# A change to a kernel

A Trainium2 kernel in raw Bass. Each change is traced through the code before it is run; then its result is given, and at the end why.

## The inputs

From the reference program:

~~~python
D_MODEL = 2048
BATCH = 1
SEQ = 256
DEPTH = 1
N_META = 16
GLA_HEADS = 4
GLA_KDIM = D_MODEL // 2
GLA_VDIM = D_MODEL
GLA_DK = GLA_KDIM // GLA_HEADS
GLA_DV = GLA_VDIM // GLA_HEADS
GLA_GATE_RANK = 16
GLA_GATE_TAU = 16.0
GLA_CHUNK = 64
MLA_HEADS = D_MODEL // 128
MLA_Q_LORA = D_MODEL // 4
MLA_KV_LORA = D_MODEL // 4
MLA_NOPE = 128
MLA_ROPE = 64
MLA_QK = MLA_NOPE + MLA_ROPE
MLA_V = 128
ROPE_THETA = 10000.0
Q_BLOCK = 128
FF_HIDDEN = -(-(8 * D_MODEL) // (3 * 256)) * 256
EPS = 1e-6
IN_SPLITS = (GLA_KDIM, GLA_KDIM, GLA_VDIM, GLA_VDIM, GLA_GATE_RANK,
             MLA_Q_LORA, MLA_KV_LORA, MLA_ROPE, D_MODEL, D_MODEL)
N_IN = sum(IN_SPLITS)
kernel_name = "hybrid_gla_mla_gated_block"
_drawn_inputs = setup_inputs
def setup_inputs(seed: int = 0) -> dict:
    key = jax.random.key(seed)
    ks = jax.random.split(key, 20)
    f32 = jnp.float32
    def nrm(k, shape, fan_in):
        return jax.random.normal(k, shape, f32) * (fan_in ** -0.5)
    def gain(k, shape):
        return 1.0 + 0.02 * jax.random.normal(k, shape, f32)
    return {
        "x": jax.random.normal(ks[0], (BATCH, SEQ, D_MODEL), f32),
        "meta_tokens": jax.random.normal(ks[1], (N_META, D_MODEL), f32),
        "norm1_g": gain(ks[2], (DEPTH, D_MODEL)),
        "w_in": nrm(ks[3], (DEPTH, D_MODEL, N_IN), D_MODEL),
        "gla_gate_w2": nrm(ks[4], (DEPTH, GLA_GATE_RANK, GLA_KDIM), GLA_GATE_RANK),
        "gla_gate_b": 0.1 * jax.random.normal(ks[5], (DEPTH, GLA_KDIM), f32),
        "gla_onorm_g": gain(ks[6], (DEPTH, GLA_DV)),
        "w_branch_a": nrm(ks[7], (DEPTH, GLA_VDIM, D_MODEL), GLA_VDIM),
        "q_a_norm_g": gain(ks[8], (DEPTH, MLA_Q_LORA)),
        "w_uq": nrm(ks[9], (DEPTH, MLA_Q_LORA, MLA_HEADS * MLA_QK), MLA_Q_LORA),
        "kv_a_norm_g": gain(ks[10], (DEPTH, MLA_KV_LORA)),
        "w_ukv": nrm(ks[11], (DEPTH, MLA_KV_LORA, MLA_HEADS * (MLA_NOPE + MLA_V)), MLA_KV_LORA),
        "q_norm_g": gain(ks[12], (DEPTH, MLA_QK)),
        "k_norm_g": gain(ks[13], (DEPTH, MLA_QK)),
        "w_branch_b": nrm(ks[14], (DEPTH, MLA_HEADS * MLA_V, D_MODEL), MLA_HEADS * MLA_V),
        "w_out": nrm(ks[15], (DEPTH, D_MODEL, D_MODEL), D_MODEL),
        "norm2_g": gain(ks[16], (DEPTH, D_MODEL)),
        "w_gate_up": nrm(ks[17], (DEPTH, D_MODEL, 2 * FF_HIDDEN), D_MODEL),
        "w_down": nrm(ks[18], (DEPTH, FF_HIDDEN, D_MODEL), FF_HIDDEN),
    }
def setup_inputs(seed=0):
    import zlib
    import numpy as np
    out = dict(_drawn_inputs(seed))
    spreads = {}
    factors = {'norm1_g': 3.769,
     'gla_gate_b': 3.622,
     'gla_onorm_g': 7.954,
     'q_a_norm_g': 8.0,
     'kv_a_norm_g': 8.0,
     'q_norm_g': 8.0,
     'k_norm_g': 8.0,
     'norm2_g': 13.071}
    for name, (base, spread) in spreads.items():
        noise = np.random.default_rng([zlib.crc32(name.encode()), seed]).standard_normal(out[name].shape)
        drawn = base * np.exp(spread * noise) if base else spread * noise
        out[name] = __import__('jax').numpy.asarray(drawn.astype(out[name].dtype))
    for name, factor in factors.items():
        out[name] = (out[name] * factor).astype(out[name].dtype)
    return out
~~~

## The kernel

This version passes the check below. Parts that the changes do not touch are left out, as marked.

~~~python
from contextlib import ExitStack
import numpy as np
import concourse.bass as bass
from concourse import mybir
F32 = mybir.dt.float32
F32R = mybir.dt.float32r
I32 = mybir.dt.int32
ACT = mybir.ActivationFunctionType
ALU = mybir.AluOpType
P = 128
D = 2048
META = 16
SEQ = 256
L = META + SEQ
KT = D // P
EPS = 1e-6
GLA_HEADS, DK, DV, RANK, TAU, CHUNK = 4, 256, 512, 16, 16.0, 64
HEADS, LORA, NOPE, ROPE, DVM = 16, 512, 128, 64, 128
QK = NOPE + ROPE
LT = LORA // P
FF = 5632
FT = FF // P
NEG = -1e30
LN_EXP = "natural_log_exp_and_others"
C_Q, C_K, C_V, C_R = 0, 1024, 2048, 4096
C_LR = 6144
C_CQ = C_LR + RANK
C_CKV = C_CQ + LORA
C_KR = C_CKV + LORA
C_ZA = C_KR + ROPE
C_ZB = C_ZA + D
PANEL = 2048
RAW, SPL = 4, 2
PAIRS = HEADS // 2
P_LAT = 1
P_MLA, N_MLA = P_LAT + 8, 4
P_GLA, N_GLA = P_MLA + N_MLA * PAIRS, 12
P_MRG, N_MRG = P_GLA + N_GLA * GLA_HEADS, 12
P_OUT, N_OUT = P_MRG + N_MRG * 4, 4
P_FF, N_FF = P_OUT + N_OUT * 4, 4
P_DN, N_DN = P_FF + N_FF * (FF // 256), 4
PANELS = P_DN + N_DN * (FT // 4)
G_1, G_2, G_O, G_QA, G_KVA, G_QN, G_QR, G_KN, G_KR, G_B, G_ALL = 0, 16, 32, 36, 40, 44, 45, 46, 47, 48, 56
TOK = ((0, META), (META, META + P), (META + P, L))
def wait(eng, sem, value):
    if isinstance(value, int) and value <= 0:
        return
    eng.wait_ge(sem, value)
class Chain:
    def __init__(self, eng, sem):
        self.eng, self.sem, self.total, self.base, self.k = eng, sem, 0, 0, 0
    def link(self, ins):
        self.k += 1
        ins.then_inc(self.sem, 1)
        self.eng.wait_ge(self.sem, self.base + self.k)
    def enter(self, turn, per):
        self.close()
        self.base, self.per = turn * per + self.total, per
    def leave(self, turns):
        assert self.k == self.per, (self.k, self.per)
        self.total += turns * self.per
        self.base, self.k = self.total, 0
    def close(self):
        self.total += self.k
        self.base, self.k = self.total, 0
def build(nc, x, meta, w_in, w2, w_a, w_uq, w_ukv, w_b, w_out, w_gu, w_dn, gains, consts, out):
    ctx = ExitStack()
    with ctx:
        def sem(name):
            return ctx.enter_context(nc.semaphore(name))
        BASE = 16512
        top = [0]
        def put(name, shape, dt=F32, at=None):
            size = -(-4 * int(np.prod(shape[1:])) // 32) * 32
            if at is None:
                at = top[0]
                top[0] += size
            return nc.alloc_sbuf_tensor_at(name, list(shape), dt, offset=BASE + at)
        raw = [put(f"raw{s}", [P, PANEL]) for s in range(RAW)]
# ... lines 80 to 83 left out
        gain = put("gain", [P, G_ALL])
# ... lines 85 to 98 left out
        lrT = put("lrT", [RANK, L])
        work = top[0]
        ckv_hi = put("ckv_hi", [P, LT, L], F32R)
        ckv_lo = put("ckv_lo", [P, LT, L], F32R)
        cq_hi = put("cq_hi", [P, LT, SEQ], F32R)
        cq_lo = put("cq_lo", [P, LT, SEQ], F32R)
# ... lines 105 to 107 left out
        qn = put("qn", [P, 2, SEQ])
        qr = put("qr", [P, SEQ])
        qrg = put("qrg", [P, SEQ])
        kn = put("kn", [P, 2, L])
        vm0 = put("vm0", [META, 2, DVM])
        vm = put("vm", [P, 2, 2, DVM])
# ... lines 114 to 135 left out
        kr = put("kr", [ROPE, L])
# ... lines 137 to 139 left out
        lat = put("lat", [P, 2, LT, L])
# ... lines 141 to 203 left out
        psum = ctx.enter_context(nc.psum_tensor("psum", [P, 8, 512], F32))
        def pair(b, n):
            return psum[:, b:b + 2, 0:n]
# ... lines 207 to 209 left out
        used = sem("used")
        act_own, dve_own, pool_own = sem("act_own"), sem("dve_own"), sem("pool_own")
        block = ctx.enter_context(nc.Block())
        def after(p0, per, i, j):
            return i * (2 * per) + 2 * (p0 + j + 1)
        def raw_value(p0, per, i, j):
            p = p0 + j
            return i * (16 * per // RAW) + 16 * (p // RAW + 1)
        def slot(p0, j, n):
            return (p0 + j) % n
        UQ_PARTS = ((0, NOPE, 0), (NOPE, QK, LT * 2 * NOPE))
        def uq_part(t, a, b, at, from_raw):
            if from_raw:
                return t[:, 0:LT * 2 * QK].rearrange("p (k h c) -> p k h c", k=LT, h=2)[:, :, :, a:b]
            return t[:, at:at + LT * 2 * (b - a)].rearrange("p (k h c) -> p k h c", k=LT, h=2)
        S = {}
        def s(name):
            if name not in S:
                S[name] = sem(name)
            return S[name]
        FREE = {"pe": ("norm_sums", "o_added", "p_turned"),
                "act": ("sr_out", "o_out", "ro_done"),
                "dve": ("x2_out0", "x2_out1", "af_done", "gated", "merged", "a_lo_done")}
        def free_at_start(eng, owner):
            for name in FREE[owner]:
                eng.sem_inc(s(name), 1)
        @block.sync
        def _(sp):
            def load(p0, per, i, j, dst, src):
                if p0 + j >= RAW:
                    sp.wait_ge(lo_done, after(p0, per, i, j) - 2 * RAW)
                sp.dma_start(dst, src).then_inc(raw_in[slot(p0, j, RAW)], 16)
            def wide(p0, per, i, j, w, row0, col0):
                dst = raw[slot(p0, j, RAW)][:, :].rearrange("p (k c) -> p k c", k=8)
                src = w[row0:row0 + 8 * P, :].rearrange("(k p) c -> p k c", p=P)[:, :, bass.ds(col0, 256)]
                load(p0, per, i, j, dst, src)
            sp.dma_start(ident[:, :], consts["ident"]).then_inc(s("ident_in"), 16)
            sp.dma_start(xm[:, :], meta).then_inc(s("xm_in"), 16)
            xv = x.rearrange("o (t p) d -> p (o t) d", p=P)
            for f in range(4):
                sp.dma_start(xn[:, :, f * 512:(f + 1) * 512], xv[:, :, f * 512:(f + 1) * 512]).then_inc(s(f"xn_in{f}"), 16)
            sp.dma_start(gain[:, :], gains).then_inc(s("gain_in"), 16)
            small = raw[0][:, 0:KT * (RANK + ROPE)].rearrange("p (k c) -> p k c", k=KT)
            wk = w_in.rearrange("(k p) c -> p k c", p=P)
            sp.dma_start(small[:, :, 0:RANK], wk[:, :, C_LR:C_LR + RANK]).then_inc(s("lr_in"), 16)
            sp.dma_start(small[:, :, RANK:], wk[:, :, C_KR:C_KR + ROPE]).then_inc(raw_in[0], 16)
            for j in range(3):
                wide(P_LAT, 8, 0, j, w_in, (j % 2) * 8 * P, C_CQ + 256 * (j // 2))
            for t, name in ((rot2, "rot2"), (dup, "dup"), (causal, "causal"), (cos2, "cos2"), (sin2, "sin2"),
                            (inchunk, "inchunk"), (keep, "keep")):
                sp.dma_start(t[:], consts[name]).then_inc(s(f"const_{name}"), 16)
            for j in range(3, 8):
                wide(P_LAT, 8, 0, j, w_in, (j % 2) * 8 * P, C_CQ + 256 * (j // 2))
            uq = w_uq.rearrange("(k p) c -> p k c", p=P)
            ukv = w_ukv.rearrange("(k p) c -> p k c", p=P)
            with sp.Fori(0, PAIRS) as i:
                uq_col, ukv_col = sp.snap(i * (2 * QK)), sp.snap(i * 512)
                load(P_MLA, N_MLA, i, 0, raw[slot(P_MLA, 0, RAW)][:, 0:LT * 2 * QK].rearrange("p (k c) -> p k c", k=LT),
                     uq[:, :, bass.ds(uq_col, 2 * QK)])
                load(P_MLA, N_MLA, i, 1, raw[slot(P_MLA, 1, RAW)][:, :].rearrange("p (k c) -> p k c", k=LT),
                     ukv[:, :, bass.ds(ukv_col, 512)])
                for kh in range(2):
                    wide(P_MLA, N_MLA, i, 2 + kh, w_in, kh * 8 * P, i * 256 + C_ZB)
            with sp.Fori(0, GLA_HEADS) as i:
                for j, col in enumerate((C_K, C_Q)):
                    for kh in range(2):
                        wide(P_GLA, N_GLA, i, 2 * j + kh, w_in, kh * 8 * P, i * DK + col)
                    if j == 0:
                        sp.wait_ge(s("om_out"), PAIRS)
                        sp.dma_start(w2h[:, :], w2[:, bass.ds(i * DK, DK)]).then_inc(s("w2_in"), 16)
                for b in range(2):
                    for kh in range(2):
# ... lines 282 to 292 left out
            with sp.Fori(0, 4) as i:
                for b in range(2):
                    for kh in range(2):
                        wide(P_OUT, N_OUT, i, 2 * b + kh, w_out, kh * 8 * P, i * 512 + 256 * b)
                    sp.wait_ge(used, after(P_MRG, N_MRG, 3, 11))
                    sp.wait_ge(used, after(P_OUT, N_OUT, i, 2 * b + 1) - 2 * N_OUT)
                    sp.dma_start(xs[:, b], xv[:, :, bass.ds(i * 512 + 256 * b, 256)]).then_inc(s(f"xs_in{b}"), 16)
            with sp.Fori(0, FF // 256) as i:
                for j in range(2):
# ... lines 302 to 309 left out
            for c in range(4):
                sp.wait_ge(s("yn_done"), 2 * (c + 1))
                sp.dma_start(ov[:, :, c * 512:(c + 1) * 512], yn[:, c % 2]).then_inc(s(f"out_done{c}"), 16)
            for c in range(4):
# ... lines 314 to 317 left out
            def mult(o, a):
                return nc.gpsimd.tensor_tensor(o, a, a, ALU.mult)
# ... lines 320 to 363 left out
        def _(act):
            own = Chain(act, act_own)
            free_at_start(act, "act")
            A = nc.scalar.activation
            def split(p0, per, i, j, n=PANEL, uq=False):
                if p0 + j >= PANELS and isinstance(i, int) and i == 0:
                    return
                act.wait_ge(raw_in[slot(p0, j, RAW)], raw_value(p0, per, i, j))
                hi, src = whi[slot(p0, j, SPL)], raw[slot(p0, j, RAW)]
                for half in range(2):
                    if p0 + j >= SPL:
                        act.wait_ge(used, after(p0, per, i, j) - 2 * SPL - 1 + half)
                    if uq:
                        part = UQ_PARTS[half]
                        A(uq_part(hi, *part, False), uq_part(src, *part, True), ACT.Copy).then_inc(hi_done, 1)
                    else:
                        cols = slice(half * n // 2, (half + 1) * n // 2)
                        A(hi[:, cols], src[:, cols], ACT.Copy).then_inc(hi_done, 1)
            def panel_over(p0, per, i, j, uq=False):
                split(p0, per, i, j + SPL, uq=uq)
                act.wait_ge(used, after(p0, per, i, j))
            def rstd(o, sums, n):
                own.link(A(o, sums, ACT.Ln, bias=EPS, scale=1.0 / n))
                return A(o, o, ACT.Exp, scale=-0.5)
# ... lines 388 to 398 left out
                if g == 5:
                    split(0, 1, 0, 1)
            panel_over(0, 1, 0, 0)
            A(lrT[:, :], psum[0:RANK, 0, 0:L], ACT.Copy).then_inc(s("lr_out"), 1)
            A(kr[:, :], psum[0:ROPE, 1, 0:L], ACT.Copy).then_inc(s("kr_out"), 1)
            for b in range(4):
                side, lo, n = (0, META, SEQ) if b < 2 else (1, 0, L)
                for kh in range(2):
                    panel_over(P_LAT, 8, 0, 2 * b + kh, uq=b == 3 and kh == 0)
                A(lat[:, side, 2 * (b % 2):2 * (b % 2) + 2, lo:L], pair(2 * (b % 2), n), ACT.Copy).then_inc(s("lat_out"), 1)
                if b % 2:
                    act.wait_ge(s("lat_sums"), side + 1)
                    rstd(rlat[:, side, lo:L], psum[:, 6 + side, 0:n], LORA).then_inc(s("rlat_done"), 1)
                    act.wait_ge(s("lat_done"), side + 1)
                    A((cq_hi if side == 0 else ckv_hi)[:, :, :], lat[:, side, :, lo:L], ACT.Copy).then_inc(s("lat_hi"), 1)
            def pt_out(i):
                act.wait_ge(s("p_turned"), i + 1)
                wait(act, s("pv_done"), i - 1)
                A(pt0[:, :, :], psum[0:META, 6:8, 0:SEQ], ACT.Copy)
                A(pt1[:, :, :], psum[:, 6:8, SEQ:2 * SEQ], ACT.Copy)
                A(pt2[:, :, :], psum[:, 4, 0:2 * P].rearrange("p (h q) -> p h q", h=2), ACT.Copy).then_inc(s("pt_out"), 1)
            def om_out(i):
                act.wait_ge(s("pv_done"), i)
                dst = o_mla[:, bass.ds(i * 2 - 2, 2), :]
                A(dst, psum[:, 7, :].rearrange("p (h q) -> p h q", h=2), ACT.Copy).then_inc(s("om_out"), 1)
            def mla_turn(i, first, last):
                panel_over(P_MLA, N_MLA, i, 0)
                A(qn[:, :, :], psum[:, 0, :].rearrange("p (h q) -> p h q", h=2), ACT.Copy).then_inc(s("qn_out"), 1)
                if not first:
                    pt_out(i)
                panel_over(P_MLA, N_MLA, i, 1)
                A(qr[:, :], psum[:, 1, 0:SEQ], ACT.Copy).then_inc(s("qr_out"), 1)
                A(qrg[:, :], psum[:, 1, 0:SEQ], ACT.Copy, scale=gain[:, G_QR:G_QR + 1]).then_inc(s("qrg_out"), 1)
                A(kn[:, :, :], pair(2, L), ACT.Copy).then_inc(s("kn_out"), 1)
                if not first:
                    om_out(i)
                A(vm0[:, :, :], psum[0:META, 1, SEQ:2 * SEQ].rearrange("p (h d) -> p h d", h=2), ACT.Copy)
                A(vm[:, :, :, :].rearrange("p t h d -> p (t h d)"), psum[:, 5, :], ACT.Copy).then_inc(s("vm_out"), 1)
                panel_over(P_MLA, N_MLA, i, 2, uq=not last)
                act.wait_ge(s("norm_sums"), i + 2)
                own.link(A(rq[:, :, :], psum[:, 4, :].rearrange("p (h q) -> p h q", h=2), ACT.Ln, bias=EPS, scale=1.0 / QK))
                A(rq[:, :, :], rq[:, :, :], ACT.Exp, scale=-0.5).then_inc(s("rq_done"), 1)
                A(rk[:, 0, :], psum[:, 1, 0:L], ACT.Ln, bias=EPS, scale=1.0 / QK)
                own.link(A(rk[:, 1, :], psum[:, 5, 0:L], ACT.Ln, bias=EPS, scale=1.0 / QK))
                A(rk[:, :, :], rk[:, :, :], ACT.Exp, scale=-0.5).then_inc(s("rk_done"), 1)
                panel_over(P_MLA, N_MLA, i, 3)
                A(zb[:, bass.ds(i * 2, 1), :], psum[:, 0:1, 0:SEQ], ACT.Copy)
                A(zb[:, bass.ds(i * 2 + 1, 1), :], psum[:, 6:7, 0:SEQ], ACT.Copy).then_inc(s("zb_out"), 1)
                act.wait_ge(s("nb_done"), i + 1)
                for h in range(2):
                    A(sc0[:, h, :], sc0[:, h, :], ACT.Exp, bias=nb[:, 2 * h:2 * h + 1], scale=QK ** -0.5,
                      accum_out=sm[:, 2 * h:2 * h + 1])
                    A(sc1[:, h, :], sc1[:, h, :], ACT.Exp, bias=nb[:, 2 * h + 1:2 * h + 2], scale=QK ** -0.5,
                      accum_out=sm[:, 2 * h + 1:2 * h + 2]).then_inc(s("p_exp"), 1)
# ... lines 453 to 487 left out
                def v_out(b):
                    act.wait_ge(s("v_turned"), i * 2 + (b + 1))
                    act.wait_ge(s("o_added"), i + 1)
                    c = slice(256 * b, 256 * b + 256)
                    A(va[:, :, c], psum[:, 4 + b, :].rearrange("p (t d) -> p t d", t=2), ACT.Copy)
                    A(va0[:, c], psum[0:META, 7, DK:2 * DK], ACT.Copy).then_inc(s("v_out"), 1)
# ... lines 494 to 516 left out
            def o_his(dst, src):
                for q in range(4):
                    A(dst[:, 4 * q:4 * q + 4, :], src[:, 4 * q:4 * q + 4, :], ACT.Copy).then_inc(s("o_hi"), 1)
# ... lines 520 to 579 left out
        def _(dve):
            own = Chain(dve, dve_own)
            V = nc.vector
            free_at_start(dve, "dve")
            def split(p0, per, i, j, n=PANEL, uq=False):
                k = slot(p0, j, SPL)
                lo, hi, src = wlo[k], whi[k], raw[slot(p0, j, RAW)]
                for half in range(2):
                    dve.wait_ge(hi_done, after(p0, per, i, j) - 1 + half)
                    if uq:
                        part = UQ_PARTS[half]
                        V.tensor_tensor(uq_part(lo, *part, False), uq_part(src, *part, True),
                                        uq_part(hi, *part, False).bitcast(F32), ALU.subtract).then_inc(lo_done, 1)
                    else:
                        cols = slice(half * n // 2, (half + 1) * n // 2)
                        V.tensor_tensor(lo[:, cols], src[:, cols], hi[:, cols].bitcast(F32), ALU.subtract).then_inc(lo_done, 1)
            def panel_over(p0, per, i, j, uq=False):
                split(p0, per, i, j + SPL, uq=uq)
                dve.wait_ge(used, after(p0, per, i, j))
            for f in range(KT):
                dve.wait_ge(s("xT_out"), f + 1)
# ... lines 601 to 617 left out
            panel_over(0, 1, 0, 0)
            dve.wait_ge(s("kr_out"), 1)
            V.tensor_tensor(krsq[:, :], kr[:, :], kr[:, :], ALU.mult).then_inc(s("kr_sq"), 1)
            V.tensor_scalar(krg[:, :], kr[:, :], gain[0:ROPE, G_KR:G_KR + 1], None, ALU.mult).then_inc(s("krg_done"), 1)
            for b in range(4):
                side, lo = (0, META) if b < 2 else (1, 0)
                for kh in range(2):
                    panel_over(P_LAT, 8, 0, 2 * b + kh, uq=b == 3 and kh == 0)
                if b == 0:
                    dve.wait_ge(s("kr_dup"), 1)
                    dve.wait_ge(s("const_cos2"), 16)
# ... lines 629 to 631 left out
                    V.tensor_tensor(krr[:, :], krc[:, :], krn[:, :], ALU.add).then_inc(s("krr_done"), 1)
                dve.wait_ge(s("lat_out"), b + 1)
                t = slice(2 * (b % 2), 2 * (b % 2) + 2)
                V.tensor_tensor(latsq[:, side, t, lo:L], lat[:, side, t, lo:L], lat[:, side, t, lo:L],
                                ALU.mult).then_inc(s("lat_sq"), 1)
                if b % 2:
                    dve.wait_ge(s("rlat_done"), side + 1)
                    g0 = G_QA if side == 0 else G_KVA
                    for k in range(LT):
                        last = V.scalar_tensor_tensor(lat[:, side, k, lo:L], lat[:, side, k, lo:L],
                                                      gain[:, g0 + k:g0 + k + 1], rlat[:, side, lo:L], ALU.mult, ALU.mult)
                    last.then_inc(s("lat_done"), 1)
                    dve.wait_ge(s("lat_hi"), side + 1)
                    hi, lw = (cq_hi, cq_lo) if side == 0 else (ckv_hi, ckv_lo)
                    V.tensor_tensor(lw[:, :, :], lat[:, side, :, lo:L], hi[:, :, :].bitcast(F32),
                                    ALU.subtract).then_inc(s("lat_lo"), 1)
            def half(h):
                return slice(ROPE * h, ROPE * h + ROPE)
            def mla_turn(i, last_one):
                panel_over(P_MLA, N_MLA, i, 0)
                panel_over(P_MLA, N_MLA, i, 1)
                panel_over(P_MLA, N_MLA, i, 2, uq=not last_one)
                dve.wait_ge(s("norm_sums"), i + 2)
                dve.wait_ge(s("qrg_out"), i + 1)
                V.tensor_tensor(qc[:, :], qrg[:, :], cos2[:, META:L], ALU.mult)
                own.link(V.tensor_tensor(qsn[:, :], sin2[:, META:L], psum[:, 7, 0:SEQ], ALU.mult))
                own.link(V.tensor_tensor(qc[:, :], qc[:, :], qsn[:, :], ALU.add))
                dve.wait_ge(s("rq_done"), i + 1)
                for h in range(2):
                    V.scalar_tensor_tensor(qs[:, h, :], qn[:, h, :], gain[:, G_QN:G_QN + 1], rq[:, h, :], ALU.mult, ALU.mult)
                    V.tensor_tensor(qrs[half(h), :], qc[half(h), :], rq[half(h), h, :], ALU.mult)
                dve.wait_ge(s("rk_done"), i + 1)
                for h in range(2):
                    V.scalar_tensor_tensor(ks[:, h, :], kn[:, h, :], gain[:, G_KN:G_KN + 1], rk[:, h, :], ALU.mult, ALU.mult)
                    last = V.tensor_tensor(krs[half(h), h, :], krr[half(h), :], rk[half(h), h, :], ALU.mult)
                last.then_inc(s("qk_done"), 1)
                panel_over(P_MLA, N_MLA, i, 3)
                dve.wait_ge(s("scores"), i + 1)
                dve.wait_ge(s("p_turned"), i + 1)
                dve.wait_ge(s("const_causal"), 16)
                V.memset(tick[:, :], 0.0)
                for h in range(2):
                    V.tensor_tensor_reduce(out=sc0[:, h, :], in0=psum[:, 4 + h, 0:META + P], in1=causal[:, P:L], scale=1.0,
                                           scalar=-3e38, op0=ALU.add, op1=ALU.max, accum_out=mx[:, 2 * h:2 * h + 1])
                    last = V.tensor_tensor_reduce(out=sc1[:, h, :], in0=psum[:, 4 + h, META + P:META + P + L], in1=causal[:, :],
                                                  scale=1.0, scalar=-3e38, op0=ALU.add, op1=ALU.max,
                                                  accum_out=mx[:, 2 * h + 1:2 * h + 2])
                own.link(last)
                V.tensor_scalar(nb[:, :], mx[:, :], -(QK ** -0.5), None, ALU.mult).then_inc(s("nb_done"), 1)
                dve.wait_ge(s("p_exp"), 2 * i + 2)
                own.link(V.reciprocal(rs[:, :], sm[:, :]))
                for h in range(2):
                    V.tensor_scalar(sc0[:, h, :], sc0[:, h, :], rs[:, 2 * h:2 * h + 1], None, ALU.mult)
                    last = V.tensor_scalar(sc1[:, h, :], sc1[:, h, :], rs[:, 2 * h + 1:2 * h + 2], None, ALU.mult)
                last.then_inc(s("p_done"), 1)
# ... lines 687 to 759 left out
            def o_los(n, dst, src, hi):
                for q in range(4):
                    t = slice(4 * q, 4 * q + 4)
                    dve.wait_ge(s("o_hi"), 4 * n + q + 1)
                    V.tensor_tensor(dst[:, t, :], src[:, t, :], hi[:, t, :].bitcast(F32), ALU.subtract).then_inc(s("o_lo"), 1)
# ... lines 765 to 830 left out
        def _(pe):
            M = nc.tensor.matmul
            free_at_start(pe, "pe")
            def three(o, a, b, start, stop, skip=False):
                M(o, a[0], b[0], start=start, stop=False, skip_group_check=skip)
                M(o, a[0], b[1], start=False, stop=False, skip_group_check=skip)
                return M(o, a[1], b[0], start=False, stop=stop, skip_group_check=skip)
            def panel(p0, per, i, j):
                pe.wait_ge(lo_done, after(p0, per, i, j) - 1)
                k = slot(p0, j, SPL)
                return whi[k], wlo[k]
            def second_half(p0, per, i, j, last=None):
                if last is not None:
                    last.then_inc(used, 1)
                pe.wait_ge(lo_done, after(p0, per, i, j))
            def wide(p0, per, i, j, kh, b0, src, lo=META, start=True):
                banks = b0 if isinstance(b0, tuple) else (b0, b0 + 1)
                hi_lo = [w[:, :].rearrange("p (k c) -> p k c", k=8) for w in panel(p0, per, i, j)]
                n = L - lo if src is h_pair else SEQ
                for k in range(8):
                    kk = 8 * kh + k
                    rhs = [t[:, kk, lo:L] if src is h_pair else t[:, kk, :] for t in src]
                    for m in range(2):
                        lhs = [w[:, k, m * P:(m + 1) * P] for w in hi_lo]
                        last = three(psum[:, banks[m], 0:n], lhs, rhs, start and kh == 0 and k == 0, kh == 1 and k == 7)
                    if k == 3:
                        second_half(p0, per, i, j, last)
                last.then_inc(used, 1)
            h_pair = (h_hi, h_lo)
            pe.wait_ge(s("ident_in"), 16)
            pe.wait_ge(s("xm_in"), 16)
            def x_sum(f):
                if f < 12:
                    pe.wait_ge(s("x_sq2"), f // 4 + 1)
                else:
                    pe.wait_ge(s("x_sq"), f + 1)
                return M(psum[:, 4, 0:L], ones[:, :], xsq[:, f, :], start=f == 0, stop=f == KT - 1)
# ... lines 868 to 885 left out
            for k in range(KT):
                if k == KT // 2:
                    second_half(0, 1, 0, 0)
                if k % 2 == 0:
                    pe.wait_ge(s("h_lo_done"), k // 2 + 1)
                rhs = [t[:, k, :] for t in h_pair]
                three(psum[0:RANK, 0, 0:L], [w[:, k, 0:RANK] for w in hi_lo], rhs, k == 0, k == KT - 1)
                last = three(psum[0:ROPE, 1, 0:L], [w[:, k, RANK:] for w in hi_lo], rhs, k == 0, k == KT - 1)
            last.then_inc(used, 2)
            def lat_sum(side):
                lo = META if side == 0 else 0
                pe.wait_ge(s("lat_sq"), 2 * side + 2)
                for k in range(LT):
                    last = M(psum[:, 6 + side, 0:L - lo], ones[:, :], latsq[:, side, k, lo:L], start=k == 0, stop=k == LT - 1)
                last.then_inc(s("lat_sums"), 1)
            for b in range(4):
                if b > 1:
                    pe.wait_ge(s("lat_out"), b - 1)
                if b == 0:
                    pe.wait_ge(s("kr_out"), 1)
                for kh in range(2):
                    wide(P_LAT, 8, 0, 2 * b + kh, kh, 2 * (b % 2), h_pair, META if b < 2 else 0)
                    if b == 0 and kh == 0:
                        pe.wait_ge(s("krg_done"), 1)
                        pe.wait_ge(s("const_dup"), 16)
                        M(psum[:, 4, 0:L], dup[:, 0, :], krg[:, :], start=True, stop=True)
                        M(psum[:, 5, 0:L], dup[:, 1, :], krg[:, :], start=True, stop=True).then_inc(s("kr_dup"), 1)
                    if b == 2 and kh == 0:
                        lat_sum(0)
            lat_sum(1)
            def mla_norms(i):
                pe.wait_ge(s("mla_sq"), i + 1)
                pe.wait_ge(s("vm_out"), i + 1)
                for h in range(2):
                    M(psum[:, 4, h * SEQ:(h + 1) * SEQ], ones[:, :], qnsq[:, h, :], start=True, stop=True)
                    M(psum[:, 1 + 4 * h, 0:L], ones[:, :], knsq[:, h, :], start=True, stop=True)
                M(psum[:, 7, 0:SEQ], rot2[:, :], qrg[:, :], start=True, stop=True).then_inc(s("norm_sums"), 1)
            def mla_scores(i):
                pe.wait_ge(s("qk_done"), i + 1)
                for h in range(2):
                    for t, (c0, n) in enumerate(((0, META + P), (META + P, L))):
                        o = psum[:, 4 + h, c0:c0 + n]
                        q = slice(t * P, (t + 1) * P)
                        M(o, qs[:, h, q], ks[:, h, 0:n], start=True, stop=False)
                        last = M(o, qrs[:, q], krs[:, h, 0:n], start=False, stop=True)
                last.then_inc(s("scores"), 1)
            def mla_turn_p(i):
                T = nc.tensor.transpose
                pe.wait_ge(s("p_done"), i)
                for h in range(2):
                    for t, sc in enumerate((sc0, sc1)):
                        q = slice(t * P, (t + 1) * P)
                        T(psum[0:META, 6 + h, q], sc[:, h, 0:META], ident[:, :])
                        T(psum[:, 6 + h, SEQ + t * P:SEQ + (t + 1) * P], sc[:, h, META:META + P], ident[:, :])
                    last = T(psum[:, 4, h * P:(h + 1) * P], sc1[:, h, META + P:L], ident[:, :])
                last.then_inc(s("p_turned"), 1)
            def mla_pv(i):
                pe.wait_ge(s("pt_out"), i)
                for h in range(2):
                    o = psum[:, 7, h * SEQ:(h + 1) * SEQ]
                    M(o, vm0[:, h, :], pt0[:, h, :], start=True, stop=False)
                    M(o, vm[:, 0, h, :], pt1[:, h, :], start=False, stop=False)
                    last = M(o[:, P:SEQ], vm[:, 1, h, :], pt2[:, h, :], start=False, stop=True)
                last.then_inc(s("pv_done"), 1)
            def mla_turn(i, first):
                hi_lo = panel(P_MLA, N_MLA, i, 0)
                nope = [uq_part(w, *UQ_PARTS[0], False) for w in hi_lo]
                rope = [w[:, LT * 2 * NOPE:LT * 2 * QK].rearrange("p (k c) -> p k c", k=LT) for w in hi_lo]
                if first:
                    pe.wait_ge(s("lat_lo"), 1)
                    pe.wait_ge(s("lat_out"), 4)
                else:
                    pe.wait_ge(s("zb_out"), i)
                c_q = (cq_hi, cq_lo)
                for h in range(2):
                    for k in range(LT):
                        last = three(psum[:, 0, h * SEQ:(h + 1) * SEQ], [w[:, k, h, :] for w in nope], [t[:, k, :] for t in c_q],
                              k == 0, k == LT - 1)
                second_half(P_MLA, N_MLA, i, 0, last)
                for k in range(LT):
                    last = three(psum[:, 1, 0:SEQ], [w[:, k, :] for w in rope], [t[:, k, :] for t in c_q],
                                 k == 0, k == LT - 1)
                last.then_inc(used, 1)
                hi_lo = [w[:, :].rearrange("p (k h c) -> p k h c", k=LT, h=2) for w in panel(P_MLA, N_MLA, i, 1)]
                second_half(P_MLA, N_MLA, i, 1)
                if first:
                    pe.wait_ge(s("lat_lo"), 2)
                for h in range(2):
                    for k in range(LT):
                        three(psum[:, 2 + h, 0:L], [w[:, k, h, 0:NOPE] for w in hi_lo], [ckv_hi[:, k, :], ckv_lo[:, k, :]],
                              k == 0, k == LT - 1)
                if not first:
                    mla_turn_p(i)
                for t, (a, b) in enumerate(TOK):
                    o = psum[0:META, 1, SEQ:2 * SEQ] if t == 0 else psum[:, 5, (t - 1) * SEQ:t * SEQ]
                    o = o.rearrange("p (h d) -> p h d", h=2)
                    for k in range(LT):
                        last = three(o, [ckv_hi[:, k, a:b], ckv_lo[:, k, a:b]], [w[:, k, :, NOPE:] for w in hi_lo],
                                     k == 0, k == LT - 1)
                last.then_inc(used, 2)
                if not first:
                    mla_pv(i)
                pe.wait_ge(s("qn_out"), i + 1)
                wide(P_MLA, N_MLA, i, 2, 0, (0, 6), h_pair)
                if not first:
                    pe.wait_ge(s("om_out"), i)
                mla_norms(i)
                wide(P_MLA, N_MLA, i, 3, 1, (0, 6), h_pair)
                mla_scores(i)
# ... lines 995 to 1000 left out
            def turn_values(i, b):
# ... lines 1002 to 1006 left out
                T = nc.tensor.transpose
# ... lines 1008 to 1013 left out
            def gla_turn(i):
                G = (P_GLA, N_GLA, i)
# ... lines 1016 to 1029 left out
                T = nc.tensor.transpose
# ... lines 1031 to 1088 left out
            def merge_turn(i, first):
                for b in range(2):
                    G = (P_MRG, N_MRG, i)
# ... lines 1092 to 1159 left out
            def down(i, c, first, last_one):
                hi_lo = [w[:, :].rearrange("p (k c) -> p k c", k=4) for w in panel(P_DN, N_DN, i, c)]
                for k in range(4):
                    if k == 2:
                        second_half(P_DN, N_DN, i, c, last)
                    rhs = [t[:, bass.ds(i * 4 + k, 1), :].rearrange("p a q -> p (a q)") for t in (a_hi, a_lo)]
                    for m in range(4):
                        o = psum[:, 2 * c + m // 2, (m % 2) * SEQ:(m % 2 + 1) * SEQ]
                        last = three(o, [w[:, k, m * P:(m + 1) * P] for w in hi_lo], rhs,
                                     first and k == 0 and m % 2 == 0, last_one and k == 3, skip=True)
                last.then_inc(used, 1)
# ... lines 1171 to 1181 left out
            def turn(c):
                pe.wait_ge(s("y_done"), c + 1)
                for t in range(2):
                    for m in range(4):
                        last = nc.tensor.transpose(psum[:, 2 * c + t, m * P:(m + 1) * P], yT[:, c % 2, m, t * P:(t + 1) * P],
                                                   ident[:, :])
                last.then_inc(s("y_turned"), 1)
# ... lines 1189 to 1193 left out
def tables():
# ... lines 1195 to 1204 left out
    ang = np.tile(np.arange(L, dtype=f32)[None, :] * inv[:, None], (4, 1))
# ... lines 1206 to 1208 left out
    return {
        "ident": np.eye(P, dtype=f32),
        "rot2": np.kron(np.eye(2, dtype=f32), swap),
        "dup": np.stack([np.tile(eye, (1, 2)), np.tile(swap, (1, 2))], 1),
# ... lines 1213 to 1218 left out
def kernel(x, meta_tokens, norm1_g, w_in, gla_gate_w2, gla_gate_b, gla_onorm_g, w_branch_a, q_a_norm_g, w_uq,
# ... lines 1220 to 1222 left out
    def columns(g):
        return np.asarray(g).reshape(-1, P).T
# ... lines 1225 to 1237 left out
    ap = {n: nc.dram_tensor(n, a.shape, mybir.dt.from_np(a.dtype), kind="ExternalInput").ap() for n, a in arrays.items()}
    out = nc.dram_tensor("out", (1, SEQ, D), F32, kind="ExternalOutput").ap()
    def two_d(n):
        a = ap[f"in_{n}"]
        return a.rearrange("o k c -> (o k) c")
# ... lines 1243 to 1248 left out
~~~

## The check

Each version is built for the chip and then run in the instruction-level simulator with its race detector on. The run must end, and the outputs must be finite and agree with the reference within bounds. A version can fail by a data race, a semaphore race, a deadlock, NaN or inf, wrong values, a read of memory that it has not written, or a refusal by the build. The simulator fills memory that was never written with NaN and refuses most reads of bytes that still belong to an earlier tile.

## Change 1, to the kernel above

~~~diff
--- before.py
+++ after.py
@@ -253,21 +253,31 @@
             wk = w_in.rearrange("(k p) c -> p k c", p=P)
             sp.dma_start(small[:, :, 0:RANK], wk[:, :, C_LR:C_LR + RANK]).then_inc(s("lr_in"), 16)
             sp.dma_start(small[:, :, RANK:], wk[:, :, C_KR:C_KR + ROPE]).then_inc(raw_in[0], 16)
+            def latent(j):
+                wide(P_LAT, 8, 0, j, w_in, (j % 2) * 8 * P, (C_CKV, C_CQ)[j // 4] + 256 * (j // 2 % 2))
             for j in range(3):
-                wide(P_LAT, 8, 0, j, w_in, (j % 2) * 8 * P, C_CQ + 256 * (j // 2))
+                latent(j)
             for t, name in ((rot2, "rot2"), (dup, "dup"), (causal, "causal"), (cos2, "cos2"), (sin2, "sin2"),
                             (inchunk, "inchunk"), (keep, "keep")):
                 sp.dma_start(t[:], consts[name]).then_inc(s(f"const_{name}"), 16)
             for j in range(3, 8):
-                wide(P_LAT, 8, 0, j, w_in, (j % 2) * 8 * P, C_CQ + 256 * (j // 2))
+                latent(j)
             uq = w_uq.rearrange("(k p) c -> p k c", p=P)
             ukv = w_ukv.rearrange("(k p) c -> p k c", p=P)
-            with sp.Fori(0, PAIRS) as i:
+            def load_uq(i, j, col):
+                load(P_MLA, N_MLA, i, j, raw[slot(P_MLA, j, RAW)][:, 0:LT * 2 * QK].rearrange("p (k c) -> p k c", k=LT),
+                     uq[:, :, bass.ds(col, 2 * QK)])
+            def load_ukv(i, j, col):
+                load(P_MLA, N_MLA, i, j, raw[slot(P_MLA, j, RAW)][:, :].rearrange("p (k c) -> p k c", k=LT),
+                     ukv[:, :, bass.ds(col, 512)])
+            load_ukv(0, 0, 0)
+            load_uq(0, 1, 0)
+            for kh in range(2):
+                wide(P_MLA, N_MLA, 0, 2 + kh, w_in, kh * 8 * P, C_ZB)
+            with sp.Fori(1, PAIRS) as i:
                 uq_col, ukv_col = sp.snap(i * (2 * QK)), sp.snap(i * 512)
-                load(P_MLA, N_MLA, i, 0, raw[slot(P_MLA, 0, RAW)][:, 0:LT * 2 * QK].rearrange("p (k c) -> p k c", k=LT),
-                     uq[:, :, bass.ds(uq_col, 2 * QK)])
-                load(P_MLA, N_MLA, i, 1, raw[slot(P_MLA, 1, RAW)][:, :].rearrange("p (k c) -> p k c", k=LT),
-                     ukv[:, :, bass.ds(ukv_col, 512)])
+                load_uq(i, 0, uq_col)
+                load_ukv(i, 1, ukv_col)
                 for kh in range(2):
                     wide(P_MLA, N_MLA, i, 2 + kh, w_in, kh * 8 * P, i * 256 + C_ZB)
             with sp.Fori(0, GLA_HEADS) as i:
@@ -399,18 +409,18 @@
                 if g == 5:
                     split(0, 1, 0, 1)
             panel_over(0, 1, 0, 0)
-            A(lrT[:, :], psum[0:RANK, 0, 0:L], ACT.Copy).then_inc(s("lr_out"), 1)
-            A(kr[:, :], psum[0:ROPE, 1, 0:L], ACT.Copy).then_inc(s("kr_out"), 1)
+            A(lrT[:, :], psum[0:RANK, 6, 0:L], ACT.Copy).then_inc(s("lr_out"), 1)
+            A(kr[:, :], psum[0:ROPE, 7, 0:L], ACT.Copy).then_inc(s("kr_out"), 1)
             for b in range(4):
-                side, lo, n = (0, META, SEQ) if b < 2 else (1, 0, L)
+                side, lo, n = (0, 0, L) if b < 2 else (1, META, SEQ)
                 for kh in range(2):
-                    panel_over(P_LAT, 8, 0, 2 * b + kh, uq=b == 3 and kh == 0)
+                    panel_over(P_LAT, 8, 0, 2 * b + kh, uq=b == 3 and kh == 1)
                 A(lat[:, side, 2 * (b % 2):2 * (b % 2) + 2, lo:L], pair(2 * (b % 2), n), ACT.Copy).then_inc(s("lat_out"), 1)
                 if b % 2:
                     act.wait_ge(s("lat_sums"), side + 1)
                     rstd(rlat[:, side, lo:L], psum[:, 6 + side, 0:n], LORA).then_inc(s("rlat_done"), 1)
                     act.wait_ge(s("lat_done"), side + 1)
-                    A((cq_hi if side == 0 else ckv_hi)[:, :, :], lat[:, side, :, lo:L], ACT.Copy).then_inc(s("lat_hi"), 1)
+                    A((ckv_hi if side == 0 else cq_hi)[:, :, :], lat[:, side, :, lo:L], ACT.Copy).then_inc(s("lat_hi"), 1)
             def pt_out(i):
                 act.wait_ge(s("p_turned"), i + 1)
                 wait(act, s("pv_done"), i - 1)
@@ -422,18 +432,30 @@
                 dst = o_mla[:, bass.ds(i * 2 - 2, 2), :]
                 A(dst, psum[:, 7, :].rearrange("p (h q) -> p h q", h=2), ACT.Copy).then_inc(s("om_out"), 1)
             def mla_turn(i, first, last):
+                def queries_out():
+                    A(qn[:, :, :], psum[:, 0, :].rearrange("p (h q) -> p h q", h=2), ACT.Copy).then_inc(s("qn_out"), 1)
+                def rope_out():
+                    A(qr[:, :], psum[:, 1, 0:SEQ], ACT.Copy).then_inc(s("qr_out"), 1)
+                    A(qrg[:, :], psum[:, 1, 0:SEQ], ACT.Copy, scale=gain[:, G_QR:G_QR + 1]).then_inc(s("qrg_out"), 1)
+                def values_out():
+                    A(vm0[:, :, :], psum[0:META, 1, SEQ:2 * SEQ].rearrange("p (h d) -> p h d", h=2), ACT.Copy)
+                    A(vm[:, :, :, :].rearrange("p t h d -> p (t h d)"), psum[:, 5, :], ACT.Copy).then_inc(s("vm_out"), 1)
                 panel_over(P_MLA, N_MLA, i, 0)
-                A(qn[:, :, :], psum[:, 0, :].rearrange("p (h q) -> p h q", h=2), ACT.Copy).then_inc(s("qn_out"), 1)
-                if not first:
+                if first:
+                    act.wait_ge(s("lat_lo"), 2)
+                    A(kn[:, :, :], pair(2, L), ACT.Copy).then_inc(s("kn_out"), 1)
+                    values_out()
+                    panel_over(P_MLA, N_MLA, i, 1)
+                    queries_out()
+                    rope_out()
+                else:
+                    queries_out()
                     pt_out(i)
-                panel_over(P_MLA, N_MLA, i, 1)
-                A(qr[:, :], psum[:, 1, 0:SEQ], ACT.Copy).then_inc(s("qr_out"), 1)
-                A(qrg[:, :], psum[:, 1, 0:SEQ], ACT.Copy, scale=gain[:, G_QR:G_QR + 1]).then_inc(s("qrg_out"), 1)
-                A(kn[:, :, :], pair(2, L), ACT.Copy).then_inc(s("kn_out"), 1)
-                if not first:
+                    panel_over(P_MLA, N_MLA, i, 1)
+                    rope_out()
+                    A(kn[:, :, :], pair(2, L), ACT.Copy).then_inc(s("kn_out"), 1)
                     om_out(i)
-                A(vm0[:, :, :], psum[0:META, 1, SEQ:2 * SEQ].rearrange("p (h d) -> p h d", h=2), ACT.Copy)
-                A(vm[:, :, :, :].rearrange("p t h d -> p (t h d)"), psum[:, 5, :], ACT.Copy).then_inc(s("vm_out"), 1)
+                    values_out()
                 panel_over(P_MLA, N_MLA, i, 2, uq=not last)
                 act.wait_ge(s("norm_sums"), i + 2)
                 own.link(A(rq[:, :, :], psum[:, 4, :].rearrange("p (h q) -> p h q", h=2), ACT.Ln, bias=EPS, scale=1.0 / QK))
@@ -620,9 +642,9 @@
             V.tensor_tensor(krsq[:, :], kr[:, :], kr[:, :], ALU.mult).then_inc(s("kr_sq"), 1)
             V.tensor_scalar(krg[:, :], kr[:, :], gain[0:ROPE, G_KR:G_KR + 1], None, ALU.mult).then_inc(s("krg_done"), 1)
             for b in range(4):
-                side, lo = (0, META) if b < 2 else (1, 0)
+                side, lo = (0, 0) if b < 2 else (1, META)
                 for kh in range(2):
-                    panel_over(P_LAT, 8, 0, 2 * b + kh, uq=b == 3 and kh == 0)
+                    panel_over(P_LAT, 8, 0, 2 * b + kh, uq=b == 3 and kh == 1)
                 if b == 0:
                     dve.wait_ge(s("kr_dup"), 1)
                     dve.wait_ge(s("const_cos2"), 16)
@@ -636,13 +658,13 @@
                                 ALU.mult).then_inc(s("lat_sq"), 1)
                 if b % 2:
                     dve.wait_ge(s("rlat_done"), side + 1)
-                    g0 = G_QA if side == 0 else G_KVA
+                    g0 = G_KVA if side == 0 else G_QA
                     for k in range(LT):
                         last = V.scalar_tensor_tensor(lat[:, side, k, lo:L], lat[:, side, k, lo:L],
                                                       gain[:, g0 + k:g0 + k + 1], rlat[:, side, lo:L], ALU.mult, ALU.mult)
                     last.then_inc(s("lat_done"), 1)
                     dve.wait_ge(s("lat_hi"), side + 1)
-                    hi, lw = (cq_hi, cq_lo) if side == 0 else (ckv_hi, ckv_lo)
+                    hi, lw = (ckv_hi, ckv_lo) if side == 0 else (cq_hi, cq_lo)
                     V.tensor_tensor(lw[:, :, :], lat[:, side, :, lo:L], hi[:, :, :].bitcast(F32),
                                     ALU.subtract).then_inc(s("lat_lo"), 1)
             def half(h):
@@ -889,11 +911,11 @@
                 if k % 2 == 0:
                     pe.wait_ge(s("h_lo_done"), k // 2 + 1)
                 rhs = [t[:, k, :] for t in h_pair]
-                three(psum[0:RANK, 0, 0:L], [w[:, k, 0:RANK] for w in hi_lo], rhs, k == 0, k == KT - 1)
-                last = three(psum[0:ROPE, 1, 0:L], [w[:, k, RANK:] for w in hi_lo], rhs, k == 0, k == KT - 1)
+                three(psum[0:RANK, 6, 0:L], [w[:, k, 0:RANK] for w in hi_lo], rhs, k == 0, k == KT - 1)
+                last = three(psum[0:ROPE, 7, 0:L], [w[:, k, RANK:] for w in hi_lo], rhs, k == 0, k == KT - 1)
             last.then_inc(used, 2)
             def lat_sum(side):
-                lo = META if side == 0 else 0
+                lo = 0 if side == 0 else META
                 pe.wait_ge(s("lat_sq"), 2 * side + 2)
                 for k in range(LT):
                     last = M(psum[:, 6 + side, 0:L - lo], ones[:, :], latsq[:, side, k, lo:L], start=k == 0, stop=k == LT - 1)
@@ -901,10 +923,8 @@
             for b in range(4):
                 if b > 1:
                     pe.wait_ge(s("lat_out"), b - 1)
-                if b == 0:
-                    pe.wait_ge(s("kr_out"), 1)
                 for kh in range(2):
-                    wide(P_LAT, 8, 0, 2 * b + kh, kh, 2 * (b % 2), h_pair, META if b < 2 else 0)
+                    wide(P_LAT, 8, 0, 2 * b + kh, kh, 2 * (b % 2), h_pair, 0 if b < 2 else META)
                     if b == 0 and kh == 0:
                         pe.wait_ge(s("krg_done"), 1)
                         pe.wait_ge(s("const_dup"), 16)
@@ -912,7 +932,6 @@
                         M(psum[:, 5, 0:L], dup[:, 1, :], krg[:, :], start=True, stop=True).then_inc(s("kr_dup"), 1)
                     if b == 2 and kh == 0:
                         lat_sum(0)
-            lat_sum(1)
             def mla_norms(i):
                 pe.wait_ge(s("mla_sq"), i + 1)
                 pe.wait_ge(s("vm_out"), i + 1)
@@ -947,42 +966,60 @@
                     M(o, vm[:, 0, h, :], pt1[:, h, :], start=False, stop=False)
                     last = M(o[:, P:SEQ], vm[:, 1, h, :], pt2[:, h, :], start=False, stop=True)
                 last.then_inc(s("pv_done"), 1)
-            def mla_turn(i, first):
-                hi_lo = panel(P_MLA, N_MLA, i, 0)
+            def mla_queries(i, j):
+                hi_lo = panel(P_MLA, N_MLA, i, j)
                 nope = [uq_part(w, *UQ_PARTS[0], False) for w in hi_lo]
                 rope = [w[:, LT * 2 * NOPE:LT * 2 * QK].rearrange("p (k c) -> p k c", k=LT) for w in hi_lo]
-                if first:
-                    pe.wait_ge(s("lat_lo"), 1)
-                    pe.wait_ge(s("lat_out"), 4)
-                else:
-                    pe.wait_ge(s("zb_out"), i)
                 c_q = (cq_hi, cq_lo)
                 for h in range(2):
                     for k in range(LT):
-                        last = three(psum[:, 0, h * SEQ:(h + 1) * SEQ], [w[:, k, h, :] for w in nope], [t[:, k, :] for t in c_q],
-                              k == 0, k == LT - 1)
-                second_half(P_MLA, N_MLA, i, 0, last)
+                        last = three(psum[:, 0, h * SEQ:(h + 1) * SEQ], [w[:, k, h, :] for w in nope],
+                                     [t[:, k, :] for t in c_q], k == 0, k == LT - 1)
+                second_half(P_MLA, N_MLA, i, j, last)
+                if j:
+                    pe.wait_ge(s("vm_out"), 1)
                 for k in range(LT):
                     last = three(psum[:, 1, 0:SEQ], [w[:, k, :] for w in rope], [t[:, k, :] for t in c_q],
                                  k == 0, k == LT - 1)
                 last.then_inc(used, 1)
-                hi_lo = [w[:, :].rearrange("p (k h c) -> p k h c", k=LT, h=2) for w in panel(P_MLA, N_MLA, i, 1)]
-                second_half(P_MLA, N_MLA, i, 1)
-                if first:
-                    pe.wait_ge(s("lat_lo"), 2)
+            def mla_keys(w_ukv):
                 for h in range(2):
                     for k in range(LT):
-                        three(psum[:, 2 + h, 0:L], [w[:, k, h, 0:NOPE] for w in hi_lo], [ckv_hi[:, k, :], ckv_lo[:, k, :]],
-                              k == 0, k == LT - 1)
+                        last = three(psum[:, 2 + h, 0:L], [w[:, k, h, 0:NOPE] for w in w_ukv],
+                                     [ckv_hi[:, k, :], ckv_lo[:, k, :]], k == 0, k == LT - 1)
+                return last
+            def mla_values(w_ukv, t):
+                a, b = TOK[t]
+                o = psum[0:META, 1, SEQ:2 * SEQ] if t == 0 else psum[:, 5, (t - 1) * SEQ:t * SEQ]
+                o = o.rearrange("p (h d) -> p h d", h=2)
+                for k in range(LT):
+                    last = three(o, [ckv_hi[:, k, a:b], ckv_lo[:, k, a:b]], [w[:, k, :, NOPE:] for w in w_ukv],
+                                 k == 0, k == LT - 1)
+                return last
+            def mla_turn(i, first):
                 if not first:
+                    pe.wait_ge(s("zb_out"), i)
+                    mla_queries(i, 0)
+                j = 0 if first else 1
+                w_ukv = [w[:, :].rearrange("p (k h c) -> p k h c", k=LT, h=2) for w in panel(P_MLA, N_MLA, i, j)]
+                second_half(P_MLA, N_MLA, i, j)
+                if first:
+                    pe.wait_ge(s("lat_lo"), 1)
+                    pe.wait_ge(s("lat_out"), 3)
+                    mla_values(w_ukv, 0)
+                    lat_sum(1)
+                    mla_values(w_ukv, 1)
+                    mla_values(w_ukv, 2)
+                    pe.wait_ge(s("lat_out"), 4)
+                    mla_keys(w_ukv).then_inc(used, 2)
+                    pe.wait_ge(s("lat_lo"), 2)
+                    mla_queries(i, 1)
+                else:
+                    mla_keys(w_ukv)
                     mla_turn_p(i)
-                for t, (a, b) in enumerate(TOK):
-                    o = psum[0:META, 1, SEQ:2 * SEQ] if t == 0 else psum[:, 5, (t - 1) * SEQ:t * SEQ]
-                    o = o.rearrange("p (h d) -> p h d", h=2)
-                    for k in range(LT):
-                        last = three(o, [ckv_hi[:, k, a:b], ckv_lo[:, k, a:b]], [w[:, k, :, NOPE:] for w in hi_lo],
-                                     k == 0, k == LT - 1)
-                last.then_inc(used, 2)
+                    for t in range(3):
+                        last = mla_values(w_ukv, t)
+                    last.then_inc(used, 2)
                 if not first:
                     mla_pv(i)
                 pe.wait_ge(s("qn_out"), i + 1)
~~~

### Trace

1. The diff, hunk by hunk.
   - SP: `latent(j)` loads C_CKV first and C_CQ second. Turn 0 of the MLA is peeled: ukv at j=0, uq at j=1, z_b at j=2 and 3. The loop starts at 1. Touches `raw`, `raw_in`, `lo_done`.
   - ACT: `lr` and `kr` are read from banks 6 and 7. Side 0 is now ckv (n=272), side 1 is cq (n=256). The `uq` split moves to b=3, kh=1.
   - ACT `mla_turn`: on the first turn the order is kn, vm0/vm, panel 1, qn, qr/qrg. Other turns keep the old order.
   - DVE: sides, gains and hi/lo buffers are swapped, and the `uq` split moves.
   - PE: lr/kr go to banks 6/7, the `kr_out` wait is removed, `lat_sum(1)` moves into the first turn.
   - PE `mla_turn`: split into `mla_queries`, `mla_keys`, `mla_values`. First turn: values 0, `lat_sum(1)`, values 1 and 2, keys, queries.

2. Loads. `(C_CKV, C_CQ)[j // 4] + 256 * (j // 2 % 2)` gives for j=0..7: CKV, CKV, CKV+256 twice, CQ twice, CQ+256 twice, with row halves j%2. Panel 9 (ukv) takes raw slot 1, panel 10 (uq) slot 2, panels 11 and 12 slots 3 and 0. Panel 9 waits `lo_done` ≥ 20−8 = 12, which is panel 5, the prior owner of slot 1. In turn 1, panel 13 is uq again with the unchanged formula. Consistent.

3. Do the splits see the right layout? ACT and DVE at b=3, kh=0 split j=8 (panel 9) in plain form, which is ukv. At kh=1 they split j=9 (panel 10) with `uq=True`, which is uq. In turn 0, `panel_over(…, 0)` splits panel 11 and `(…, 1)` panel 12, both plain. `(…, 2, uq=not last)` splits panel 13, uq. Closed by these indices.

4. `used` counts. Panel 9 is complete at 20: `mla_keys(w_ukv).then_inc(used, 2)` supplies 19 and 20. Panel 10: `second_half(…, last)` gives 21 after the nope part, and the final matmul gives 22. ACT overwrites half 0 of `whi[0]` for panel 12 at 21; the nope part is columns 0:1024, exactly that half. Rope at 1024:1536 is held until 22. Good.

5. Banks 6 and 7 for lr/kr. The first lr matmul waits `h_lo_done`, after the x sums and hence after the reads of transposed x as far as printed; lines 868 to 885 are left out. Bank 6 is next written by `lat_sum(0)`, at b=2 after `lat_out` ≥ 1, issued on ACT after `lr_out`; the Trainium skill calls ACT strict FIFO. Bank 7 is next written by `lat_sum(1)` after `lat_sq` ≥ 4, later still. Without the `kr_out` wait, b=0 writes banks 0 and 1, which no longer hold lr/kr. The dup matmuls keep `krg_done`.

6. Deadlock in the first turn? ACT at b=3 splits panels 9 and 10, copies `lat` (`lat_out`=4), then waits `lat_sums` ≥ 2. PE reaches `lat_sum(1)` after panel 9's `lo_done` = 20, `lat_lo` ≥ 1, `lat_out` ≥ 3 and `lat_sq` ≥ 4. ACT and DVE supply all of these before their waits on `lat_sums` and `rlat_done`. PE later waits `lat_lo` ≥ 2 before the queries, which needs only `lat_sums`. In `mla_queries`, `if j: pe.wait_ge(s("vm_out"), 1)` needs ACT past `used` ≥ 20, already given by the keys. ACT then waits 21 and 22, reached after `vm_out`. No cycle.

7. Banks in the first turn. Values 0 write bank 1 columns 256:512 after `lat_out` 3, which ends ACT's read of banks 0/1. Values 1 and 2 write bank 5 after the DVE work on dup, ordered by `lat_sq` 4. Keys write banks 2/3 after `lat_out` 4. Rope queries write bank 1 only after `vm_out`, so they do not meet the ACT read of vm0. The new start=True clears bits, not data, and vm0 is already read. Closed.

8. `kn` and `vm` on ACT come after `act.wait_ge(s("lat_lo"), 2)`, so any overlay with `lat` is finished with. `latsq` was read by the sums ACT already awaited.

9. What did `vm_out` guarantee before? `mla_norms` begins `pe.wait_ge(s("mla_sq"), i + 1)` and `pe.wait_ge(s("vm_out"), i + 1)`. It then writes bank 1 through `psum[:, 1 + 4 * h, 0:L]` at h=0 and reads `qrg` in `M(psum[:, 7, 0:SEQ], rot2[:, :], qrg[:, :], …)`. PE has no printed wait on `qrg_out`. In the old order ACT ran qr, qrg, kn, vm0, vm, so `vm_out` ≥ 1 implied that qrg was written and bank 1 read. In turn 0 the order is now kn, vm0, vm (`vm_out`=1), then `panel_over(…, 1)`, qn, qr, qrg.

10. Does another wait cover qrg in turn 0? Before the norms PE passes `qn_out` ≥ 1, incremented by the qn copy, two instructions before qrg. `wide(P_MLA, N_MLA, i, 2, …)` waits `lo_done` up to 24, panel 11, whose hi was made in ACT's `panel_over(…, 0)`, also before qrg. `mla_sq` comes from Pool, whose lines 320 to 363 are left out. The natural inputs of its squares are qn, qr and kn: `qr_out` is incremented on the qr copy, one instruction before qrg, and `kn_out` is now earlier than both. `qrg_out` is awaited on DVE in print, and only after `norm_sums`. So unless Pool waits `qrg_out`, for which squares of an unscaled `qr` give no need, nothing orders ACT's `A(qrg[:, :], psum[:, 1, 0:SEQ], …)` before PE's read of `qrg`. Nor is that bank 1 read ordered before PE's write of bank 1.

11. Size of the gap: PE runs 48 matmuls of panel 11 and Pool squares several tiles between, so values would usually come out right. The order is by timing only, though. The Trainium skill treats a TensorE write and a ScalarE read of one bank and quadrant as a collision when unsynchronised, so a detector that follows semaphores has two objects to report: `qrg` and bank 1.

12. Other turns: in `else`, rope_out precedes `values_out`, so `vm_out` ≥ i+1 covers qrg again. `zb_out` and `om_out` are unchanged.

13. Weighing. Loads, splits, counts and sides agree, and no wait cycle appears. The one fault is in turn 0: the moved `values_out()` makes `vm_out` too early to stand for qrg, and the removed implication has no printed replacement. The remaining doubt is Pool's left-out wait list before `mla_sq`. The forecast is a data race between ACT's qrg copy and PE's `mla_norms`.

Verdict before the run: it fails with a data race (chance of passing: 27 in 100).

### Result

The version failed with a data race.

~~~text
PsumBankConflict: PSUM bank conflict (core 0): PE WRITE(psum) and the earlier Activation READ(psum) both use PSUM bank 1, partitions 0-31, and nothing orders them: the earlier instruction is Activation instruction #70 and engine PE is only synchronized with Activation instructions through #69.
Prior Instruction I-886 : ACT Activation out=[dt.float32@qrg_81_set:[[256, 128], [1, 256]]] in=[dt.float32@psum_set+512:[[4096, 128], [1, 256]], 0, dt.float32@gain_59_set+45:[[56, 128], [1, 1]], 0] func=ActivationFunctionType.Copy  update:S[qrg_out]++1
Current Instruction I-3790 :  PE Matmult out=[dt.float32@psum_set+512:[[4096, 128], [1, 272]]] in=[dt.float32@knsq_87_set:[[544, 128], [1, 272]], dt.float32@ones_58_set:[[128, 128], [1, 128]]] start_tensor_calc=True stop_tensor_calc=True tile_size=(128, 128) tile_position=(0, 0) 
~~~

## Trying a fix

Steps 9 and 10 found this. Activation #70 (I-886) is the copy into `qrg`; PE, synchronized through #69, issues I-3790, the `knsq` matmul of `mla_norms` into bank 1. PE needs `qrg_out` there, covering both that write and its `qrg` read.

~~~diff
--- before.py
+++ after.py
@@ -936,4 +936,5 @@
                 pe.wait_ge(s("mla_sq"), i + 1)
                 pe.wait_ge(s("vm_out"), i + 1)
+                pe.wait_ge(s("qrg_out"), i + 1)
                 for h in range(2):
                     M(psum[:, 4, h * SEQ:(h + 1) * SEQ], ones[:, :], qnsq[:, h, :], start=True, stop=True)
~~~

`qrg_out` rises once per turn on the last ACT read of the rope queries, so the wait orders bank 1 and `qrg`. On turn 0 ACT needs `used` 22 to get there, which PE signals earlier, so no cycle forms. The next increment lies behind later PE signals. `vm_out` stays for bank 5. The remaining risk is a later fault, in turn 0 or the peeled loads, that this stop hid. Chance of passing: 88 in 100.

The patched version passed the check.

The pass confirms that the added wait orders the bank 1 pair, and that no cycle or later fault was hidden; the patched version was not run on a chip. The patch cures the fault and keeps every part of the change. It gives up only PE's freedom to start the norms before the qrg copy. In later turns `vm_out` already covers that copy. A wait before the norms in the first turn alone would also do.

## Why change 1 failed

The deciding rule is in the Trainium skill's PSUM page: two engines that touch one bank and quadrant need a semaphore between them, reads against writes included. Before the change `vm_out` was raised after qr, qrg and kn on ACT, so PE's wait on it covered the qrg copy.

On a chip nothing orders the pair, so an overlap would raise `PSUM_COLLISION`, and `qrg` could be read early; not run, and timing may often hide it.

The trace in hindsight. The forecast was right. Steps 9 and 10 decided it, and both hold. Step 6 is loose in one point: PE raises `used` to 21 before its wait on `vm_out`, and only 22 after it; there is no cycle either way. Recounted: panel 9 complete at `used` 20, panel 10 at 21 and 22, and 48 matmuls (8 × 2 × 3) for panel 11. Step 10 rested on Pool's left-out waits before `mla_sq`; the result shows that they do not cover the qrg copy. The `qrg` data race that step 11 adds was not reported; the patched version orders it by the same wait.

To carry over. When copies on one engine are reordered, list for each semaphore they raise which earlier copies its waiters relied on, and check that each waiter that reuses a bank or reads a buffer is still ordered after the last of them, by that semaphore or by another.
